# A change to a kernel

A Trainium2 kernel in Tile for eight cores. Each change is traced through the code before it is run; then its result is given, and at the end why.

## The inputs

From the reference program:

~~~python
D_MODEL = 1024
BATCH = 1
SEQ = 512
DEPTH = 2
GRID_W = 64
CTX_LEN = 256
HEAD_DIM = 64
A_HEADS = D_MODEL // 128
A_KV_HEADS = A_HEADS // 4
A_GROUP = A_HEADS // A_KV_HEADS
B_HEADS = D_MODEL // 256
B_VDIM = 2 * HEAD_DIM
A_WIDTH = A_HEADS * HEAD_DIM
B_WIDTH = B_HEADS * B_VDIM
D_MIX = A_WIDTH + B_WIDTH
A_Q = A_HEADS * HEAD_DIM
A_KV = A_KV_HEADS * HEAD_DIM
B_QK = B_HEADS * 2 * HEAD_DIM
B_V = B_HEADS * B_VDIM
COL_SIZES = (A_Q, A_KV, A_KV, B_QK, B_QK, B_V)
D_IN = sum(COL_SIZES)
D_FF = ((8 * D_MODEL // 3 + 127) // 128) * 128
CONV_W = 3
Q_BLOCK = 128
ROPE_THETA = 10000.0
EPS = 1e-6
kernel_name = "hybrid_gqa_diffattn_convffn_dit"
_drawn_inputs = setup_float32
def setup_float32(seed: int = 0) -> dict:
    key = jax.random.key(0)
    ks = jax.random.split(key, 24)
    f32 = jnp.float32
    nrm = lambda k, shape, s: jax.random.normal(k, shape, f32) * s
    return {
        "x": nrm(ks[0], (BATCH, SEQ, D_MODEL), 1.0),
        "c": nrm(ks[1], (BATCH, D_MODEL), 1.0),
        "ctx": nrm(ks[2], (BATCH, CTX_LEN, D_MODEL), 1.0),
        "c_ctx": nrm(ks[3], (D_MODEL,), 1.0),
        "w_ada": nrm(ks[4], (DEPTH, D_MODEL, 6 * D_MODEL), 0.3 * D_MODEL ** -0.5),
        "b_ada": nrm(ks[5], (DEPTH, 6 * D_MODEL), 0.02),
        "g_attn": 1.0 + nrm(ks[6], (DEPTH, D_MODEL), 0.02),
        "w_in": nrm(ks[7], (DEPTH, D_MODEL, D_IN), D_MODEL ** -0.5),
        "g_qa": 1.0 + nrm(ks[8], (DEPTH, HEAD_DIM), 0.02),
        "g_ka": 1.0 + nrm(ks[9], (DEPTH, HEAD_DIM), 0.02),
        "lam_q1": nrm(ks[10], (DEPTH, HEAD_DIM), 0.1),
        "lam_k1": nrm(ks[11], (DEPTH, HEAD_DIM), 0.1),
        "lam_q2": nrm(ks[12], (DEPTH, HEAD_DIM), 0.1),
        "lam_k2": nrm(ks[13], (DEPTH, HEAD_DIM), 0.1),
        "g_sub": 1.0 + nrm(ks[14], (DEPTH, B_VDIM), 0.02),
        "w_o": nrm(ks[15], (DEPTH, D_MIX, D_MODEL), D_MIX ** -0.5),
        "g_ffn": 1.0 + nrm(ks[16], (DEPTH, D_MODEL), 0.02),
        "w_up": nrm(ks[17], (DEPTH, D_MODEL, 2 * D_FF), D_MODEL ** -0.5),
        "conv_w": nrm(ks[18], (DEPTH, CONV_W, 2 * D_FF), CONV_W ** -0.5),
        "conv_b": nrm(ks[19], (DEPTH, 2 * D_FF), 0.02),
        "w_down": nrm(ks[20], (DEPTH, D_FF, D_MODEL), D_FF ** -0.5),
        "g_final": 1.0 + nrm(ks[21], (D_MODEL,), 0.02),
    }
def setup_float32(seed=0):
    import zlib
    import numpy as np
    out = dict(_drawn_inputs(seed))
    spreads = {}
    factors = {'g_attn': 8.0,
     'g_qa': 8.0,
     'g_ka': 8.0,
     'lam_q1': 8.0,
     'lam_k1': 8.0,
     'lam_q2': 4.483,
     'lam_k2': 3.747,
     'g_sub': 8.0,
     'g_ffn': 8.0,
     'conv_b': 8.0,
     'g_final': 2.742}
    for name, (base, spread) in spreads.items():
        noise = np.random.default_rng([zlib.crc32(name.encode()), seed]).standard_normal(out[name].shape)
        drawn = base * np.exp(spread * noise) if base else spread * noise
        out[name] = __import__('jax').numpy.asarray(drawn.astype(out[name].dtype))
    for name, factor in factors.items():
        out[name] = (out[name] * factor).astype(out[name].dtype)
    return out
def setup_inputs():
    return {k: jnp.asarray(v).astype(jnp.bfloat16) for k, v in setup_float32(0).items()}
~~~

## The kernel

This version passes the check below. Parts that the changes do not touch are left out, as marked.

~~~python
import math
import numpy as np
import ml_dtypes
from concourse import mybir
import concourse.bass as bass
BF = mybir.dt.bfloat16
F32 = mybir.dt.float32
HF = mybir.dt.float16
YS = 1.0 / 16
AF = mybir.ActivationFunctionType
ALU = mybir.AluOpType
AX = mybir.AxisListType
G = [list(range(8))]
EPS = 1e-6
D = 1024
NL, NCX = 512, 256
FF = 2816
FS = 352
CT = [(0, 128), (128, 128), (256, 96)]
def input_shard_spec():
    return {}
def _tables():
# ... lines 23 to 43 left out
    col = np.tile(np.arange(64, dtype=np.float32), rows)
# ... lines 45 to 52 left out
def kernel(tc, ins, outs):
    nc = tc.nc
    out = outs[0]
    V, S, P = nc.vector, nc.scalar, nc.gpsimd
    strict, prev = [False], [None]
    class PE:
        def _do(self, f, a, k):
            i = f(*a, **k)
            if strict[0] and prev[0] is not None:
                tc.add_manual_dep(i.ins, prev[0].ins.name, mybir.DependencyInfo(
                    mybir.DependencyClass.NoSync, mybir.DependencyReason.DATA), reason="order")
            prev[0] = i
            return i
        def matmul(self, *a, **k):
            return self._do(nc.tensor.matmul, a, k)
        def transpose(self, *a, **k):
            return self._do(nc.tensor.transpose, a, k)
    T = PE()
    cbn, csn = _tables()
    cb_d = nc.inline_tensor(cbn, name="cbtab")
    cs_d = nc.inline_tensor(csn, name="cstab")
    pid = nc.sync.partition_id()
    hd = pid // 2
    half = pid & 1
# ... lines 77 to 83 left out
    with es:
# ... lines 85 to 87 left out
        def sb(name, shape, dt=BF):
            return pool.tile(shape, dt, name=name)
        def tmp(tag, shape, dt=BF, bufs=2):
            n = int(np.prod(shape[1:]))
            tg, full, nb = tag, shape, bufs
            if tag not in ("y", "ss", "pT", "aT", "dg", "dgb", "sm", "nm", "b0", "b8", "bv", "lk", "rl", "nr", "nrc", "nw"):
# ... lines 94 to 99 left out
                t = wk.tile([128, w], dt, name=tag, tag=tg, bufs=nb)
# ... lines 101 to 103 left out
                return v
            if tag in ("lk", "bv"):
                nb = 1
            return wk.tile(shape, dt, name=tag, tag=tag, bufs=nb)
        bank = pp.tile([128, 8, 512], F32, name="bank")
        nxt = [0, None]
        pinned = set()
        def psum(shape, dt, nb):
            b = nxt[0]
            while b + nb > 8 or any(x in pinned for x in range(b, b + nb)):
                b = 0 if b + nb >= 8 else b + 1
            nxt[0] = (b + nb) % 8
            nxt[1] = set(range(b, b + nb))
            v = bank[0:shape[0], b:b + nb, :].rearrange("p b f -> p (b f)")
            if dt != F32:
# ... lines 119 to 123 left out
        def ps(shape=(128, 512), dt=F32):
            return psum(shape, dt, 1)
        def psb(shape, dt=F32):
            return psum(shape, dt, 2)
# ... lines 128 to 150 left out
        def pool_op(i):
            if trig[0] is not None:
                after(i, trig[0], sync=False)
            return i
        def ld(o, i, eng=None):
            return (eng or nc.sync).dma_start(out=o, in_=i)
        def after(x, y, sync=True):
            tc.add_manual_dep(x.ins, y.ins.name, mybir.DependencyInfo(
                mybir.DependencyClass.Sync if sync else mybir.DependencyClass.NoSync, mybir.DependencyReason.DATA), reason="order")
        crows = sb("crows", [16, 128])
        ld(crows[0:8, :], ins["c"][0].rearrange("(k p) -> k p", p=128), nc.scalar)
# ... lines 162 to 175 left out
        def ldx(t):
            return ld(xt[:, t, :], ins["x"][0, t * 128:(t + 1) * 128, :] if t < 4 else ins["ctx"][0, (t - 4) * 128:(t - 3) * 128, :])
# ... lines 178 to 240 left out
        def load_o(l):
            return [ld(wo[l][:], ins["w_o"][l, :, bass.ds(pid * 128, 128)].rearrange("(k p) f -> p k f", p=128))]
        def load_u(l):
            return [ld(wu[l][:, k2 * 4:k2 * 4 + 4, gv, :],
                       ins["w_up"][l, k2 * 512:(k2 + 1) * 512, bass.ds(pid * FS + gv * FF, FS)].rearrange("(k p) f -> p k f", p=128))
                    for gv in range(2) for k2 in range(2)]
        def load_d(l):
            return [ld(wd[l][0:w, i, :], ins["w_down"][l, bass.ds(pid * FS + o, w), :]) for i, (o, w) in enumerate(CT)]
# ... lines 249 to 268 left out
        act_last = S.activation(sil[:], pr[:], AF.Silu)
        after(act_last, first_tbl, sync=False)
        silv = sil[:].rearrange("p (t k) -> p t k", t=2)
        def nl_tables(behind):
            i = nc.scalar.preload_act_table_set("natural_log_exp_and_others")
            after(i, behind, sync=False)
        nl_tables(act_last)
        def silu_tables(behind):
            i = nc.scalar.preload_act_table_set("silu_and_others")
            after(i, behind, sync=False)
        def warm(n):
            p_ = ps()
            for _ in range(n):
                T.matmul(p_[:], ident, cb[:, 0:512], start=True, stop=True)
        def bcast(dst, src, **kw):
            s = sems.pop(0)
            dst, src = (x if isinstance(x, bass.AP) else x[:] for x in (dst, src))
            n = cc.remote_dma_broadcast_einops(dst, src, remote_sem=s, **kw)
            cc.wait_inc(s, n, acquire=[dst])
            trig[0] = cc.last_trigger
        def ag(dst, src):
            n = len((src if isinstance(src, bass.AP) else src[:]).shape)
            ax = " ".join("abcd"[:n - 1])
            return bcast(dst, src, repeat=f"R p {ax} -> S p R {ax}")
        def ada(w, nj, dst, nm):
            p = ps([128, nj * 2])
            for j in range(nj):
                for k in range(8):
                    T.matmul(p[:, j * 2:j * 2 + 2], w[:, k, j * 128:(j + 1) * 128], silv[:, :, k], start=(k == 0), stop=(k == 7))
            s = sb(nm, [128, nj * 2], F32)
            ev = V.tensor_copy(s[:], p[:])
            ag(dst, s)
            return ev
        ev0 = ada(wa0, 2, e0, "se0")
        for i_ in late:
            after(i_, ev0)
        pr = ps([128, 16], BF)
        T.transpose(pr[:], rowa[:], ident[0:16, 0:16])
# ... lines 307 to 313 left out
        def mod_in(buf, lo, n):
            V.tensor_tensor(mod[:, lo:lo + n, :], buf[:].rearrange("p r (j t) -> p (r j) t", t=2),
                            bT[:, lo:lo + n].unsqueeze(2).broadcast_to([128, n, 2]), ALU.add)
# ... lines 317 to 320 left out
        def mk_sh(l, v, nm):
            t = sb(nm, [128, 8, 2], HF)
            V.tensor_copy(t[:], mod[:, l * 48 + v * 8:l * 48 + v * 8 + 8, :])
            return t
# ... lines 325 to 345 left out
        def x_tr(p_, c, t):
            T.transpose(p_[:, c % 2, t * 128:(t + 1) * 128], xnt[t // 2][:, t % 2, c * 128:(c + 1) * 128], identh[:])
        def x_ev(p_, c):
            if c % 8 in (1, 4, 7):
                S.activation(hl0[:, c, :], p_[:, c % 2, 0:512], AF.Identity, scale=gsc0[:, c, 0:1])
                S.activation(hc0[:, c, :], p_[:, c % 2, 512:768], AF.Identity, scale=gsc0[:, c, 1:2])
            else:
                V.tensor_scalar(hl0[:, c, :], p_[:, c % 2, 0:512], gsc0[:, c, 0:1], None, ALU.mult)
                V.tensor_scalar(hc0[:, c, :], p_[:, c % 2, 512:768], gsc0[:, c, 1:2], None, ALU.mult)
# ... lines 355 to 372 left out
        def rope_tabs(l):
            m_ = {}
            for nm, src, col in (("rk", rt, 2 + l), ("dk", ident, 2 + l), ("rq", rt, l), ("dq", ident, l)):
                m_[nm] = sb(f"{nm}{l}", [128, 128], HF)
                pool_op(P.tensor_scalar(m_[nm][:], src, colq[:, col:col + 1], None, ALU.mult))
            rtabs.append(m_)
# ... lines 379 to 388 left out
        def qkv_pre(l, behind=None):
            W = win[l]
# ... lines 391 to 399 left out
            if behind:
                after(ev, behind(), sync=False)
            b8 = tmp("b8", [128, 2], F32)
            V.tensor_scalar(b8[:], b0[:, 3, :], 0.125, None, ALU.mult)
            return b0, b8
        def qkv(l, hl, hc, hook=None, pre=None):
            last = l == 1
            W = win[l]
            sh = shb[l][0]
            b0, b8 = pre if pre else qkv_pre(l)
            kbs, rb = {}, {}
            def norms(sq, n, nm, pm=None, cb=None):
                pm = psb([128, 768]) if pm is None else pm
                for lo in range(0, n, 512):
                    hi = min(n, lo + 512)
                    T.matmul(pm[:, lo:hi], blk, sq[:, lo:hi], start=True, stop=True)
                lk = tmp(nm, [128, n], F32)
                S.activation(lk[:, 0:n], pm[:, 0:n], AF.Ln, bias=eps_ap)
                if cb:
                    cb()
                ex = S.activation(lk[:, 0:n], lk[:, 0:n], AF.Exp, scale=-0.5)
                if cb:
                    after(ex, nrc_op[0], sync=False)
                return lk
            def rope_b():
                pk, kb = pkb[0], kbs["b"]
                prots = [ps([128, 512]), ps([128, 256])]
                for (lo, n, bi, co, si, dst) in ((0, 512, 1, cs[:, 0, 0:512], cs[:, 1, 0:512], kTt["b"]), (512, 256, 3, cs[:, 0, 512:768], cs[:, 1, 512:768], qTt["b"])):
                    prot = prots.pop(0)
                    T.matmul(prot[:], rth[:], kb[:, lo:lo + n], start=True, stop=True)
                    t1 = tmp("t1", [128, 512], F32)
                    t2 = tmp("t2", [128, 512], F32)
                    V.scalar_tensor_tensor(t1[:, 0:n], pk[:, lo:lo + n], b0[:, bi, 0:1], co, ALU.add, ALU.mult)
                    V.tensor_tensor(t2[:, 0:n], prot[:], si, ALU.mult)
                    V.tensor_tensor(dst[:, 0:n], t1[:, 0:n], t2[:, 0:n], ALU.add)
            pkb = []
            def rope_v(a):
                kc, ks = tmp("kc", [128, 768], HF), tmp("ks", [128, 768], HF)
                V.tensor_tensor(kc[:], kbs[a][:], cs[:, 0], ALU.mult)
                V.tensor_tensor(ks[:], kbs[a][:], cs[:, 1], ALU.mult)
                rb[a] = kc, ks
            def rope_p(a, lk=None, mid=None, behind=None):
                kc, ks = rb[a]
                pr_ = psb([128, 768])
                m_ = rtabs[l]
                for lo, hi, r_, d_ in ((0, 512, "rk", "dk"), (512, 768, "rq", "dq")):
                    r_, d_ = (m_[r_][:], m_[d_][:]) if a == "a" else (rth[:], identh[:])
                    T.matmul(pr_[:, lo:hi], d_, kc[:, lo:hi], start=True, stop=False)
                    T.matmul(pr_[:, lo:hi], r_, ks[:, lo:hi], start=False, stop=True)
                if mid:
                    mid()
                if a == "a":
                    kt_ = V.tensor_tensor(kTt[a][:, 0:512], pr_[:, 0:512], lk[:, 0:512], ALU.mult)
                    if behind:
                        after(kt_, behind[0], sync=False)
                    kt_ = V.tensor_tensor(qTt[a][:, 0:256], pr_[:, 512:768], lk[:, 512:768], ALU.mult)
                    if behind:
                        after(kt_, behind[0], sync=False)
                else:
                    S.activation(kTt[a][:, 0:512], pr_[:, 0:512], AF.Copy)
                    S.activation(qTt[a][:, 0:256], pr_[:, 512:768], AF.Copy)
            for a in "ba":
                i = 0 if a == "a" else 1
                if a == "a" and last:
                    hook("mid")
                pk = psb([128, 768])
                if a == "b":
                    pkb.append(pk)
                pinned.update(nxt[1])
                if a == "a":
                    pin_ = pin_ | nxt[1]
                else:
                    pin_ = set(nxt[1])
                for k in range(8):
                    T.matmul(pk[:, 0:512], W[a + "k"][:, k, :], hl[:, k, :], start=(k == 0), stop=(k == 7))
                    if a == "a" and last and k == 4:
                        hook("mid2")
                if a == "a":
                    rope_b()
                    pinned.difference_update(pin_)
                for k in range(8):
                    T.matmul(pk[:, 512:768], W[a + "q"][:, k, :], hl[:, k, bass.ds(half_pe * 256, 256)], start=(k == 0), stop=(k == 7))
                kb = kbs[a] = tmp("kb", [128, 768], HF)
                S.activation(kb[:, 0:512], pk[:, 0:512], AF.Identity, bias=b0[:, i, 0:1])
                S.activation(kb[:, 512:768], pk[:, 512:768], AF.Identity, bias=b0[:, i + 2, 0:1])
                if a == "a":
                    sq = tmp("sqk", [128, 768])
                    S.activation(sq[:, 0:512], pk[:, 0:512], AF.Square, bias=b0[:, 0, 0:1])
                    S.activation(sq[:, 512:768], pk[:, 512:768], AF.Square, bias=b0[:, 2, 0:1])
                if a == "a":
                    rope_v(a)
            m = 256 if last else 384
            def ctx_part(a):
                i = 0 if a == "a" else 1
                pc = ps([128, 384])
                for k in range(8):
                    T.matmul(pc[:, 0:256], W[a + "k"][:, k, :], hc[:, k, :], start=(k == 0), stop=(k == 7))
                if not last:
                    for k in range(8):
                        T.matmul(pc[:, 256:384], W[a + "q"][:, k, :], hc[:, k, bass.ds(half_pe * 128, 128)], start=(k == 0), stop=(k == 7))
                if a == "b":
                    S.activation(kTt[a][:, 512:768], pc[:, 0:256], AF.Identity, bias=b0[:, 1, 1:2])
                    if not last:
                        S.activation(qTt[a][:, 256:384], pc[:, 256:384], AF.Identity, bias=b8[:, 1:2], scale=0.125)
                else:
                    cb_ = tmp("kcb", [128, 384], HF)
                    sc_ = tmp("sqc", [128, 384])
                    S.activation(sc_[:, 0:256], pc[:, 0:256], AF.Square, bias=b0[:, 0, 1:2])
                    if last:
                        S.activation(cb_[:, 0:256], pc[:, 0:256], AF.Identity, bias=b0g[:], scale=colq[:, 2 + l:3 + l])
                    else:
                        V.tensor_scalar(cb_[:, 0:256], pc[:, 0:256], b0[:, 0, 1:2], colq[:, 2 + l:3 + l], ALU.add, ALU.mult)
                    if not last:
                        S.activation(sc_[:, 256:384], pc[:, 256:384], AF.Square, bias=b0[:, 2, 1:2])
                        V.tensor_scalar(cb_[:, 256:384], pc[:, 256:384], b0[:, 2, 1:2], gq8[:, l:l + 1], ALU.add, ALU.mult)
                    def fin_():
                        lc = norms(sc_, m, "lq", pc if last else ps([128, m]))
                        V.tensor_tensor(kTt[a][:, 512:768], cb_[:, 0:256], lc[:, 0:256], ALU.mult)
                        if not last:
                            V.tensor_tensor(qTt[a][:, 256:384], cb_[:, 256:384], lc[:, 256:384], ALU.mult)
                    return fin_
            def vbias_t(pbv, t):
                for k in range(8):
                    T.matmul(pbv[:, t, :], sh[:, k, t:t + 1].broadcast_to([128, 128]), W["v"][:, k, :], start=(k == 0), stop=(k == 7))
            def vbias(ts=(0, 1)):
                bv = tmp("bv", [128, 2, 192], F32)
                pbv = ps([128, 2, 192])
                vbias_t(pbv, 0)
                if last:
                    yield
                vbias_t(pbv, 1)
                bvt.append(bv)
                if last:
                    S.activation(bv[:], pbv[:], AF.Copy)
                else:
                    V.tensor_copy(bv[:], pbv[:])
                yield
            def values(ts, late=False):
                for t in ts:
                    pv = ps([128, 2, 192])
                    for j in range(2):
                        tt = t + j
                        for k in range(8):
                            lhs = hl[:, k, tt * 128:(tt + 1) * 128] if tt < 4 else hc[:, k, (tt - 4) * 128:(tt - 3) * 128]
                            T.matmul(pv[:, j, :], lhs, W["v"][:, k, :], start=(k == 0), stop=(k == 7))
                    def ev():
                        return V.tensor_tensor(vAB[:, t:t + 2, :], pv[:], bvt[0][:, 0 if t < 4 else 1, :].unsqueeze(1).broadcast_to([128, 2, 192]), ALU.add)
                    if late:
                        return ev
                    ev()
            bvt = []
            if last:
                nst, nmul = [], []
                b0g = tmp("b8", [128, 1], F32)
                V.tensor_tensor(b0g[:], b0[:, 0, 1:2], colq[:, 2 + l:3 + l], ALU.mult)
                nxt[0] = 4
                vb = vbias()
                next(vb)
                nxt[0] = 0
                lk_ = norms(sq, 768, "lk", None, lambda: nst.append(hook("ctx")))
                next(vb)
                nxt[0] = 2
                hm = []
                def nrb_():
                    nxt[0] = 5
                    nmul.append(nst[0]())
                    hm.append(nmul[0]())
                rope_p("a", lk_, nrb_, hm)
                nxt[0] = 4
                v0 = values([0], True)
                after(v0(), hm[0], sync=False)
                nxt[0] = 6
                ctx_part("b")
                fin_ = ctx_part("a")
                nxt[0] = 0
                hb = attend_S(l, "b", 0, 2, 0, None, [0])
                fin_()
                nxt[0] = 5
                v2 = values([2], True)
                v2()
                nxt[0] = 4
                hb = attend_S(l, "b", 0, 2, 0, hb, [1])
                nxt[0] = 0
                ha = attend_S(l, "a", 0, 2, 0, None, [0], (1, 3))
                ha = attend_S(l, "a", 0, 2, 0, ha, [1], (2, 2))
                nxt[0] = 0
                aTb = attend_T(l, "b", hb, [0], 0, None, True)
                v4 = values([4], True)
                nxt[0] = 4
                attend_T(l, "b", hb, [1], 0, aTb)
                after(v4(), last_dg[0], sync=False)
                nxt[0] = 0
                aTa = attend_T(l, "a", ha, [0], 0, None, -1)
                nxt[0] = 6
                attend_T(l, "a", ha, [1], 0, aTa, -1)
                nxt[0] = 4
            else:
                ctx_part("b")
                hook("lam")
                hb = attend_S(l, "b", 0, 2, 0, None, [0])
                rope_p("a", norms(sq, 768, "lk"))
                fin_ = ctx_part("a")
                hb = attend_S(l, "b", 0, 2, 0, hb, [1])
                hook(0)
                fin_()
                next(vbias())
                ha = attend_S(l, "a", 0, 2, 0, None, [0])
                values([0])
                aTb = attend_T(l, "b", hb, [0], 0)
                values([2])
                ha = attend_S(l, "a", 0, 2, 0, ha, [1])
                values([4])
                attend_T(l, "b", hb, [1], 0, aTb)
                aTa = attend_T(l, "a", ha, [0], 0)
                hook(1)
            pb_ = attend_P(l, "b", aTb, 2, 0, alt, True)
            if not last:
                attend_T(l, "a", ha, [1], 0, aTa)
            pb_()
            attend_P(l, "a", aTa, 2, 0, alt)
            ag(ra_l[l], alt)
        force = []
        last_dg = [None]
        last_exp, last_al = [None], [None]
        def attend_S(l, a, q0, nqt, k0, st=None, qts=None, more=(0, 0)):
            kn = 768 - k0
            if st is None:
                st = {}, {}, tmp("sm", [128, 4], F32, 4), tmp("nm", [128, 4], F32, 4)
            pt, dg, sm, nm = st
            for qt in (range(nqt) if qts is None else qts):
                pss = [psb([128, kn]) for _ in range(2)]
                los = [(lo, j) for lo in range(0, kn, 512) for j in range(2)]
                if more[0]:
                    los = [(lo, 0) for lo in range(0, kn, 512)] * more[0] + [(lo, 1) for lo in range(0, kn, 512)] * more[1]
                for lo, j in los:
                    hi = min(kn, lo + 512)
                    r = slice(j * 64, j * 64 + 64)
                    mm = T.matmul(pss[j][:, lo:hi], qTt[a][r, q0 + qt * 128:q0 + (qt + 1) * 128], kTt[a][r, k0 + lo:k0 + hi], start=True, stop=True)
                    if force:
                        after(mm, force.pop(), sync=False)
                for j in range(2):
                    x = qt * 2 + j
                    V.reduce_max(nm[:, x:x + 1], pss[j][:], axis=AX.X, negate=True)
                    pt[j, qt] = tmp("pT", [128, 768], HF, 8)
                    last_exp[0] = S.activation(pt[j, qt][:, 0:kn], pss[j][:], AF.Exp, bias=nm[:, x:x + 1], accum_out=sm[:, x:x + 1])
                V.reciprocal(sm[:, qt * 2:qt * 2 + 2], sm[:, qt * 2:qt * 2 + 2])
                for j in range(2):
                    x = qt * 2 + j
                    if a == "b" and j == 1:
                        dg[j, qt] = tmp("dgb", [128, 128], BF, 2)
                        (P if nqt == 2 else V).tensor_scalar(dg[j, qt][:], ident, sm[:, x:x + 1], nlam[:, l:l + 1], ALU.mult, ALU.mult)
                    else:
                        dg[j, qt] = tmp("dg", [128, 128], HF, 6)
                        last_dg[0] = (V if a == "a" or nqt == 1 else P).tensor_scalar(dg[j, qt][:], ident, sm[:, x:x + 1], None, ALU.mult)
            return st
        def attend_O(l, a, ptdg, q0, nqt, k0, dst):
            attend_P(l, a, attend_T(l, a, ptdg, range(nqt), k0), nqt, k0, dst)
        def attend_T(l, a, ptdg, qts, k0, aT=None, ev=False):
            pt, dg = ptdg[0:2]
            nk = 6 - k0 // 128
            if aT is None:
                aT = {j: tmp("aT", [128, 6, 256], HF if a == "a" else BF, 3) for j in range(2 if a == "a" else 1)}
            for qt in qts:
                for j in aT:
                    p_ = psb([128, nk, 128])
                    for i in range(nk):
                        c = i * 128
                        if a == "a":
                            T.matmul(p_[:, i, :], pt[j, qt][:, c:c + 128], dg[j, qt][:], start=True, stop=True)
                        else:
                            T.matmul(p_[:, i, :], pt[0, qt][:, c:c + 128], dg[0, qt][:], start=True, stop=False)
                            T.matmul(p_[:, i, :], pt[1, qt][:, c:c + 128], dg[1, qt][:], start=False, stop=True)
                    o_ = aT[j][:, 0:nk, qt * 128:(qt + 1) * 128]
                    if (j == 1) ^ bool(ev):
                        V.tensor_copy(o_, p_[:])
                    else:
                        S.activation(o_, p_[:], AF.Copy)
            return aT
        def attend_P(l, a, aT, nqt, k0, dst, split=False):
            qn = nqt * 128
            kts = list(range(k0 // 128, 6))
            nk = len(kts)
            if a == "a":
                po = ps([128, qn])
                for j in range(2):
                    for i, kt in enumerate(kts):
                        T.matmul(po[j * 64:(j + 1) * 64, :], vAB[:, kt, 0:64], aT[j][:, i, 0:qn], start=(i == 0), stop=(i == nk - 1))
                S.activation(dst[:, 0, :], po[:], AF.Copy)
            else:
                po = ps([128, qn])
                pin_ = nxt[1]
                for i, kt in enumerate(kts):
                    T.matmul(po[:], vAB[:, kt, 64:192], aT[0][:, i, 0:qn], start=(i == 0), stop=(i == nk - 1))
                sq = tmp("sqd", [128, 256])
                S.activation(sq[:, 0:qn], po[:], AF.Square)
                pm = ps([128, qn])
                if split:
                    pin_ = nxt[1] | pin_
                    pinned.update(pin_)
                def tail():
                    if split:
                        pinned.difference_update(pin_)
                    T.matmul(pm[:], o128[:], sq[:, 0:qn], start=True, stop=True)
                    rs = tmp("rsd", [128, 256], F32)
                    S.activation(rs[:, 0:qn], pm[:], AF.Ln, bias=eps_ap)
                    last_exp[0] = S.activation(rs[:, 0:qn], rs[:, 0:qn], AF.Exp, scale=-0.5)
                    last_al[0] = V.scalar_tensor_tensor(dst[:, 1, :], po[:], gsub[:, l:l + 1], rs[:, 0:qn], ALU.mult, ALU.mult)
                if split:
                    return tail
                tail()
        def wo_proj(l, buf, o, n, t):
            ph = [ps([128, 256]) for _ in range(n // 256)]
            for lo in range(0, n, 256):
                for c in range(8):
                    h, ab = c % 4, c // 4
                    w_ = 2 if n == 256 else 1
                    r0 = 2 * h + lo // 256
                    T.matmul(ph[lo // 256][:], wo[l][:, c, :], buf[:, r0:r0 + w_, ab, :], start=(c == 0), stop=(c == 7))
                V.scalar_tensor_tensor(xres[:, o + lo:o + lo + 256], ph[lo // 256][:], own[l][:, 2, t:t + 1], xres[:, o + lo:o + lo + 256], ALU.mult, ALU.add)
        def send_y(o, n, scale, hdst, sdst, nm):
            sq = tmp("sqy", [128, 512])
            y = tmp("y", [128, n], HF)
            for lo in range(0, n, 256):
                S.activation(sq[:, lo:lo + 256], xres[:, o + lo:o + lo + 256], AF.Square)
                V.tensor_scalar(y[:, lo:lo + 256], xres[:, o + lo:o + lo + 256], scale, None, ALU.mult)
            return lambda: send_b(n, sq, y, hdst, sdst)
        def send_b(n, sq, y, hdst, sdst):
            m = n // 128
            p_ = ps([128, m])
            for t in range(m):
                T.matmul(p_[:, t:t + 1], sq[:, t * 128:(t + 1) * 128], ones[:, 0:1], start=True, stop=True)
            s_ = tmp("ss", [128, m], F32)
            V.tensor_copy(s_[:], p_[:])
            ag(sdst, s_)
            ag(hdst, y)
        I32 = mybir.dt.int32
        def rsqrt_ms(o, ss, p, m):
            x, y, a = (tmp("nw", [128, 4], F32, 6) for _ in range(3))
            x, y, a = x[0:p, 0:m], y[0:p, 0:m], a[0:p, 0:m]
            V.tensor_scalar(x, ss, 1.0 / D, EPS, ALU.mult, ALU.add)
            V.tensor_scalar(y.bitcast(I32), x.bitcast(I32), 1, None, ALU.logical_shift_right)
            V.tensor_scalar(y.bitcast(I32), y.bitcast(I32), -1, 0x5F3759DF, ALU.mult, ALU.add)
            for it in range(3):
                V.tensor_tensor(a, y, y, ALU.mult)
                V.scalar_tensor_tensor(a, a, -0.5, x, ALU.mult, ALU.mult)
                V.scalar_tensor_tensor(o if it == 2 else y, a, 1.5, y, ALU.add, ALU.mult)
        nr_op, nrc_op = [None], [None]
        def norm_in(hb, st, n, newton=False, behind=(), staged=False):
            m = n // 128
            r_ = tmp("nr", [128, 4], F32)
# ... lines 750 to 759 left out
            def stage_b():
                p_ = ps([128, n])
                for t in range(m):
                    mm = T.matmul(p_[:, t * 128:(t + 1) * 128], rc_[:, t:t + 1].broadcast_to([128, 128]), identh[:], start=True, stop=True)
                    if t == 0 and behind:
                        after(mm, behind[0], sync=False)
                        if len(behind) > 1:
                            after(f_, behind[1], sync=False)
                rb_ = tmp("nrb", [128, 512], HF)
                last_exp[0] = S.activation(rb_[:, 0:n], p_[:], AF.Copy)
                def stage_c():
                    for k in range(8):
                        i_ = V.tensor_tensor(hb[:, k, :], hb[:, k, :], rb_[:, 0:n], ALU.mult)
                    return i_
                return stage_c
# ... lines 775 to 786 left out
            S.activation(pbs[:, 0:8], pb0[:, 0:8], AF.Copy)
            S.activation(pbs[0:96, 8:12], pb0[0:96, 8:12], AF.Copy)
            return lambda: ffn_bias_b(l, pbs, bf, fx)
        def ffn_bias_b(l, pb0, bf, fx):
            for i, (o, w) in enumerate(CT):
                pv_ = pb0[0:w, i * 4:i * 4 + 4].rearrange("p (g t) -> p g t", g=2)
                cvv = cv[0:w, i, l * 8:l * 8 + 8].rearrange("p (g k) -> p g k", g=2)
                f_ = V.tensor_tensor(bf[0:w, i], pv_, wsum[0:w, i, l * 2:l * 2 + 2].unsqueeze(2).broadcast_to([w, 2, 2]), ALU.mult)
                if l == 1:
                    after(f_, last_al[0], sync=False)
                V.tensor_tensor(bf[0:w, i], bf[0:w, i], cvv[:, :, 3:4].broadcast_to([w, 2, 2]), ALU.add)
                for e, tap in enumerate((0, 2)):
                    V.scalar_tensor_tensor(fx[0:w, i, :, :, e], pv_, -1.0, cvv[:, :, tap:tap + 1].broadcast_to([w, 2, 2]), ALU.mult, ALU.mult)
            return bf, fx
        def up(l, src, n, t, c0, bf, fx, tiles=(0, 1, 2), mid=None):
            for i in tiles:
                o, w = CT[i]
                cs_ = []
                for gv in range(2):
                    p_ = psb([128, n]) if gv == 0 else ps([128, n])
                    for k in range(8):
                        mu = T.matmul(p_[0:w, :], wu[l][:, k, gv, o:o + w], src[:, k, :], start=(k == 0), stop=(k == 7))
                        if uforce:
                            after(mu, uforce.pop(), sync=False)
                    if mid and gv == 1:
                        mid()
                        mid = None
                    q_ = (l * 2 + gv) * 4
                    a_ = tmp(f"cva{gv}", [128, 512], F32)
                    S.activation(a_[0:w, 0:n], p_[0:w, :], AF.Identity, scale=cv[0:w, i, q_ + 1:q_ + 2], bias=bf[0:w, i, gv, t:t + 1])
                    V.scalar_tensor_tensor(a_[0:w, 1:n], p_[0:w, 0:n - 1], cv[0:w, i, q_:q_ + 1], a_[0:w, 1:n], ALU.mult, ALU.add)
                    V.scalar_tensor_tensor(a_[0:w, 0:n - 1], p_[0:w, 1:n], cv[0:w, i, q_ + 2:q_ + 3], a_[0:w, 0:n - 1], ALU.mult, ALU.add)
                    V.tensor_tensor(a_[0:w, 0:n:n - 1], a_[0:w, 0:n:n - 1], fx[0:w, i, gv, t, :], ALU.add)
                    cs_.append(a_)
                g_ = tmp("sg", [128, 512])
                sl = S.activation(g_[0:w, 0:n], cs_[0][0:w, 0:n], AF.Silu)
                last_act[0] = V.tensor_tensor(act[0:w, i, c0:c0 + n], g_[0:w, 0:n], cs_[1][0:w, 0:n], ALU.mult)
            return sl
        dforce = []
        uforce = []
        last_act = [None]
        def down(l, c0, n, sd, rbuf, mid=None, pre=None):
            pgs = {}
            def part(c, ts):
                pg = pgs.setdefault(c, None) or psb([128, 2, 512])
                pgs[c] = pg
                for cc_ in range(2):
                    for i in ts:
                        o, w = CT[i]
                        md = T.matmul(pg[:, cc_, 0:n], wd[l][0:w, i, (c + cc_) * 128:(c + cc_ + 1) * 128], act[0:w, i, c0:c0 + n], start=(i == 0), stop=(i == 2))
                return pg, md
            part(0, (0, 1))
            part(2, (0, 1))
            for c in range(0, 8, 2):
                pg, md = part(c, (2,) if c < 4 else (0, 1, 2))
                if c == 4 and pre:
                    pre()
                if mid or c % 4 == (2 if pre else 0):
                    ev = S.activation(sd[:, c:c + 2, :], pg[:, :, 0:n], AF.Copy)
                else:
                    ev = V.tensor_copy(sd[:, c:c + 2, :], pg[:, :, 0:n])
                if pre and c >= 4:
                    after(ev, (nr_op if c == 4 else nrc_op)[0], sync=False)
                if c == 4 and mid:
                    mid(md)
            bcast(rbuf, sd, rearrange="R p S f -> S p R f")
        def reduce_in(l, c0, n, rbuf, t):
            ph = [ps([128, 256]) for _ in range(n // 256)]
            for lo in range(0, n, 256):
                for r_ in range(8):
                    T.matmul(ph[lo // 256][:], ident, rbuf[:, r_, lo:lo + 256], start=(r_ == 0), stop=(r_ == 7))
                x_ = xres[:, c0 + lo:c0 + lo + 256]
                V.scalar_tensor_tensor(x_, ph[lo // 256][:], own[l][:, 5, t:t + 1], x_, ALU.mult, ALU.add)
        hp = tc.high_priority
        pr = ps([128, 18], BF)
        T.transpose(pr[:], rowf[:], ident[0:18, 0:18])
        colf = sb("colf", [128, 18], F32)
        V.tensor_copy(colf[:], pr[:])
        modv = mod[:].rearrange("p (l v c) t -> p l v c t", l=2, v=6)
        own, gsc = [], []
        def late_mod(l):
            o = sb(f"own{l}", [128, 6, 2], F32)
            V.tensor_copy(o[:], modv[:, l, :, bass.ds(pid_v, 1), :].squeeze(2))
            gw = sb(f"gown{l}", [128, 2], F32)
            V.tensor_copy(gw[:, 0:1], cola[:, bass.ds(pid_v + 8 * l, 1)])
            V.tensor_copy(gw[:, 1:2], colf[:, bass.ds(pid_v + 8 * l, 1)])
            g_ = sb(f"gsc{l}_", [128, 2, 2], F32)
            for i, v in enumerate((1, 4)):
                V.tensor_scalar(g_[:, i, :], o[:, v, :], 1.0, gw[:, i:i + 1], ALU.add, ALU.mult)
            V.tensor_scalar(g_[:], g_[:], YS, None, ALU.mult)
            own.append(o)
            gsc.append(g_)
        xres = sb("xres", [128, 768], F32)
        nlam, gsub = sb("nlam", [128, 2], F32), sb("gsub", [128, 2], F32)
        def lambdas():
            lam = sb("lam", [128, 2, 2], F32)
            lprod = tmp("lprod", [128, 512], F32)[:, 0:256].rearrange("p (a l d) -> p a l d", a=2, l=2)
            lmv = lamv[:].rearrange("p (a b) l d -> p a b l d", b=2)
            V.tensor_tensor(lprod, lmv[:, :, 0], lmv[:, :, 1], ALU.mult)
            V.reduce_sum(lam[:], lprod, axis=AX.X)
            S.activation(lam[:], lam[:], AF.Exp)
            lam_init = [0.8 - 0.6 * math.exp(-0.3 * l) for l in range(2)]
            V.tensor_tensor(nlam[:], lam[:, 1, :], lam[:, 0, :], ALU.subtract)
            for l in range(2):
                V.tensor_scalar(nlam[:, l:l + 1], nlam[:, l:l + 1], -lam_init[l], None, ALU.add)
                V.tensor_scalar(gsub[:, l:l + 1], colf[:, 16 + l:17 + l], 1.0 - lam_init[l], None, ALU.mult)
        def hook0(step):
            if step == "lam":
                return lambdas()
            if step == 0:
                ada(wa1, 4, e1, "se1")
                load_d(1)
                return
            p = psb([128, 768], BF)
            for t in range(6):
                T.transpose(p[:, t * 128:(t + 1) * 128], xo[:, t, :], ident)
            S.activation(xres[:], p[:], AF.Copy)
            ada(wa2, 6, e2, "se2")
            rope_tabs(1)
        strict[0], prev[0] = True, None
        qkv(0, hl0, hc0, hook0)
        mod_in(e1, 16, 32)
        shb[0][1] = mk_sh(0, 3, "sh01")
        late_mod(0)
        ac = sb("ac", [128, 2, 128], HF)
        hb = attend_S(0, "b", 256, 1, 512)
        warm(5)
        cv = sb("cv", [128, 3, 16], F32)
        wsum = sb("wsum", [128, 3, 4], F32)
        for i, (o, w) in enumerate(CT):
            p = ps([128, 16], BF)
            T.transpose(p[0:w, :], crow[:, o:o + w], ident[0:16, 0:16])
            V.tensor_copy(cv[0:w, i, :], p[0:w, :])
            cvv = cv[0:w, i, :].rearrange("p (g k) -> p g k", k=4)
            V.tensor_reduce(wsum[0:w, i, :], cvv[:, :, 0:3], axis=AX.X, op=ALU.add)
        bf0, fx0 = ffn_bias(0)()
        warm(4)
        with hp():
            wo_proj(0, ra_l[0], 0, 512, 0)
            sy = send_y(0, 512, gsc[0][:, 1, 0:1], h_l[0], st_l[0], "l0")
        warm(4)
        aTb = attend_T(0, "b", hb, [0], 512)
        ha = attend_S(0, "a", 256, 1, 512)
        with hp():
            sy()
        warm(3)
        aTa = attend_T(0, "a", ha, [0], 512)
        attend_P(0, "b", aTb, 1, 512, ac)
        attend_P(0, "a", aTa, 1, 512, ac)
        ag(ra_c, ac)
        warm(6)
        with hp():
            g1 = norm_in(h_l[0], st_l[0], 512)
            silu_tables(last_exp[0])
        for i_ in load_win(1):
            after(i_, g1)
        warm(3)
        up(0, h_l[0], 512, 0, 0, bf0, fx0, (0,))
        wo_proj(0, ra_c, 512, 256, 1)
        sy = send_y(512, 256, gsc[0][:, 1, 1:2], h_c[0], st_c[0], "c0")
        sl = up(0, h_l[0], 512, 0, 0, bf0, fx0, (1, 2), sy)
        for i_ in load_u(1):
            after(i_, sl)
        mod_in(e2, 48, 48)
        shb[1][0] = mk_sh(1, 0, "sh10")
        shb[1][1] = mk_sh(1, 3, "sh11")
        late_mod(1)
        down(0, 0, 512, sdl, rd_l, lambda md: norm_in(h_c[0], st_c[0], 256, True, (md, last_act[0])))
        up(0, h_c[0], 256, 1, 512, bf0, fx0, (0, 1))
        with hp():
            reduce_in(0, 0, 512, rd_l, 0)
            sy = send_y(0, 512, gsc[1][:, 0, 0:1], h_l[1], st_l[1], "l1")
        sl = up(0, h_c[0], 256, 1, 512, bf0, fx0, (2,))
        with hp():
            sy()
        nl_tables(sl)
        fb1 = [ffn_bias(1)]
        nst = []
        down(0, 512, 256, sdc, rd_c, None, lambda: nst.append(norm_in(h_l[1], st_l[1], 512, staged=True)))
        nmul = nst[0]()
        pre1 = qkv_pre(1, nmul)
        syc = []
        def hook1(step):
            if step == "mid":
                with hp():
                    reduce_in(0, 512, 256, rd_c, 1)
                    syc.append(send_y(512, 256, gsc[1][:, 0, 1:2], h_c[1], st_c[1], "c1"))
            elif step == "mid2":
                with hp():
                    syc[0]()
            elif step == "ctx":
                with hp():
                    return norm_in(h_c[1], st_c[1], 256, staged=True)
        qkv(1, h_l[1], h_c[1], hook1, pre1)
        def gate_wd():
            g2r = wa0[:, 4:8, :].bitcast(HF).rearrange("p (h a) (b f) -> p h (a b) f", h=2, b=2)
            for hh in range(2):
                p_ = ps([128, 4, 128])
                for c in range(4):
                    dgt = tmp("dgt", [128, 128], HF)
                    f_ = V.tensor_scalar(dgt[:], ident, mod[:, 48 + 40 + hh * 4 + c, 0:1], None, ALU.mult)
                    after(f_, last_al[0], sync=False)
                    T.matmul(p_[:, c, :], ones[:], dgt[:], start=True, stop=True)
                S.activation(g2r[:, hh], p_[:], AF.Copy)
            return g2r
        def gate_b(g2r):
            wdg = wd[1].bitcast(HF)
            for i, (o, w) in enumerate(CT):
                pool_op(P.tensor_tensor(wdg[0:w, i, :], wd[1][0:w, i, :], g2r[0:w].rearrange("p a b c -> p (a b c)"), ALU.mult))
            return wdg
        g2r_ = gate_wd()
        bf1, fx1 = fb1[0]()
        warm(8)
        with hp():
            wo_proj(1, ra_l[1], 0, 512, 0)
            send_y(0, 512, gsc[1][:, 1, 0:1], h_l[2], st_l[2], "l2")()
            xs = sb("xs", [128, 8, 64])
            V.tensor_copy(xs[:].rearrange("p s (u a) -> p s u a", u=4), xres[:, 0:512].rearrange("p (u s a) -> p s u a", u=4, s=8))
            bcast(rrx, xs, rearrange="R p S f -> S p R f")
            wdg = gate_b(g2r_)
            warm(6)
            norm_in(h_l[2], st_l[2], 512)
            silu_tables(last_exp[0])
        warm(3)
        nl_tables(up(1, h_l[2], 512, 0, 0, bf1, fx1))
        sfv = wu[0][:].rearrange("p k g f -> p (k g f)")
        fin = []
        nxt[0] = (nxt[0] + nxt[0] % 2) % 8
        for q in range(2):
            p_ = ps([64, 512])
            pinned.update(nxt[1])
            for r_ in range(8):
                T.matmul(p_[r_ // 4 * 32:r_ // 4 * 32 + 32, r_ % 4 * 128:r_ % 4 * 128 + 128], rrx[:, r_, q * 32:q * 32 + 32], ident, start=(r_ % 4 == 0), stop=False)
            fin.append(p_)
        sds, pgs = [], {}
        def fpart(q, u, ts):
            if (q, u) not in pgs:
                pgs[q, u] = psb([128, 2, 512])
            pg = pgs[q, u]
            tk = slice((q * 2 + u) * 128, (q * 2 + u + 1) * 128)
            for i in ts:
                w = CT[i][1]
                for nh in range(2):
                    T.matmul(pg[:, nh, :], act[0:w, i, tk], wdg[0:w, i, nh * 512:(nh + 1) * 512], start=(i == 0), stop=(i == 2))
            return pg
# ... lines 1032 to 1046 left out
        for q in range(2):
            p_ = fin[q]
            for u in range(2):
                for nh in range(2):
                    T.matmul(p_[nh * 32:nh * 32 + 32, :], selv[:, u, 0:32], rf[q][:, u, nh * 512:nh * 512 + 512], start=False, stop=(u == 1))
            j = tmp("fj", [64, 512], F32)
            S.activation(j[:], p_[:], AF.Square, accum_out=fss[:, q:q + 1])
            pt_ = ps([64, 1])
            T.matmul(pt_[:], pair[:], fss[:, q:q + 1], start=True, stop=True)
            S.activation(fss[:, 2 + q:3 + q], pt_[:], AF.Ln, scale=1.0 / D, bias=epst[0:64, 0:1])
            S.activation(fss[:, 2 + q:3 + q], fss[:, 2 + q:3 + q], AF.Exp, scale=-0.5)
            V.scalar_tensor_tensor(fo[:, q, :], p_[:], fss[:, 2 + q:3 + q], gfin[:], ALU.mult, ALU.mult)
            ag(ro[q], fo[:, q, :])
            for nh in range(2):
                for u in range(2):
                    (nc.sync if u == 0 else nc.scalar).dma_start(out=ov[q * 2 + u][:, :, nh * 512:nh * 512 + 512], in_=ro[q][nh * 32 + u * 16:nh * 32 + u * 16 + 16])
~~~

## The check

Each version is built for the chip and then run in the instruction-level simulator with its race detector on. The run must end, and the outputs must be finite and agree with the reference within bounds. A version can fail by a data race, a semaphore race, a deadlock, NaN or inf, wrong values, a read of memory that it has not written, or a refusal by the build. The simulator fills memory that was never written with NaN and refuses most reads of bytes that still belong to an earlier tile. Tile gives a tile its slot at its first write; tiles of one tag take their slots in the order in which the code first writes them, while other ready work may be reordered; a deadlock over slots is found when the kernel is built.

## Change 1, to the kernel above

~~~diff
--- before.py
+++ after.py
@@ -594,27 +594,43 @@
                 attend_T(l, "a", ha, [1], 0, aTa, -1)
                 nxt[0] = 4
             else:
+                nxt[0] = 6
                 ctx_part("b")
                 hook("lam")
-                hb = attend_S(l, "b", 0, 2, 0, None, [0])
+                nxt[0] = 0
+                hb = attend_S(l, "b", 0, 2, 0, None, [0], (0, 0))
+                nxt[0] = 4
                 rope_p("a", norms(sq, 768, "lk"))
+                nxt[0] = 4
+                hb = attend_S(l, "b", 0, 2, 0, hb, [1], (1, 1))
+                nxt[0] = 0
                 fin_ = ctx_part("a")
-                hb = attend_S(l, "b", 0, 2, 0, hb, [1])
+                nxt[0] = 2
+                next(vbias())
                 hook(0)
+                nxt[0] = 1
                 fin_()
-                next(vbias())
+                nxt[0] = 4
                 ha = attend_S(l, "a", 0, 2, 0, None, [0])
+                nxt[0] = 3
                 values([0])
+                nxt[0] = 0
+                ha = attend_S(l, "a", 0, 2, 0, ha, [1], (1, 1))
+                nxt[0] = 4
                 aTb = attend_T(l, "b", hb, [0], 0)
-                values([2])
-                ha = attend_S(l, "a", 0, 2, 0, ha, [1])
-                values([4])
+                v2 = values([2], True)
+                v4 = values([4], True)
+                after(v2(), last_dg[0], sync=False)
+                v4()
+                nxt[0] = 0
                 attend_T(l, "b", hb, [1], 0, aTb)
-                aTa = attend_T(l, "a", ha, [0], 0)
+                nxt[0] = 2
+                aTa = attend_T(l, "a", ha, [0], 0, None, -1)
                 hook(1)
+                nxt[0] = 6
+                attend_T(l, "a", ha, [1], 0, aTa, -1)
+                nxt[0] = 2
             pb_ = attend_P(l, "b", aTb, 2, 0, alt, True)
-            if not last:
-                attend_T(l, "a", ha, [1], 0, aTa)
             pb_()
             attend_P(l, "a", aTa, 2, 0, alt)
             ag(ra_l[l], alt)
@@ -904,6 +920,7 @@
             ada(wa2, 6, e2, "se2")
             rope_tabs(1)
         strict[0], prev[0] = True, None
+        nxt[0] = 0
         qkv(0, hl0, hc0, hook0)
         mod_in(e1, 16, 32)
         shb[0][1] = mk_sh(0, 3, "sh01")
~~~

### Trace

1. Hunks in order.
- Layer 0 branch of `qkv`: explicit `nxt[0]` values place PSUM groups. The second b score block moves before `ctx_part("a")`. `vbias` and `hook(0)` move before `fin_()`. Score blocks get `more` arguments.
- Same branch: `values([2])` and `values([4])` become deferred evictions, with one NoSync edge to `last_dg[0]`. `aTa` evicts with `ev=-1`. The second a transpose moves after `hook(1)`.
- Tail: `if not last: attend_T(...)` is removed from between `attend_P(..., True)` and `pb_()`.
- Before `qkv(0, ...)`: `nxt[0] = 0`.

2. Are pins still held when the branch chooses banks? In the `"ba"` loop both `pk` allocations are pinned, `pin_ = pin_ | nxt[1]` joins them, and after `rope_b()` comes `pinned.difference_update(pin_)`. The set is empty at the branch, so each forced `nxt[0]` is honoured. The psum use inside `qkv_pre` is partly left out, so the exact `pk` banks may be shifted. All `pk` reads (`rope_b`, the `kb` and `sq` activations) are written before the branch, so any overwrite by a forced bank comes later in code order. Tile tracks those reads because every view is cut from the one tile `bank`.

3. Bank walk, first part. `ctx_part("b")` takes bank 6 and is evicted by S at once. b qt 0 takes (0,1) and (2,3), both drained by `reduce_max` and Exp inside the call. `norms` takes (4,5), evicted to `lk` in SBUF. `rope_p` takes (6,7), evicted by the two V multiplies. b qt 1 takes (4,5) and (6,7). `ctx_part("a")` takes bank 0, read into `sc_` and `cb_`. Nothing is overwritten before its read in code order.

4. Second part. `vbias` takes bank 2, with both groups and the copy inside one `next`, since `if last: yield` is skipped. `hook(0)` runs `ada` in bank 3, evicted by `V.tensor_copy`. `fin_` takes `ps([128, m])` in bank 1, 384 columns. a qt 0 takes (4,5) and (6,7); `values([0])` takes bank 3 and evicts immediately; a qt 1 takes (0,1) and (2,3) after that eviction. Closed.

5. Third part, where evictions are deferred. `nxt[0] = 4`: `attend_T(b,[0])` has only j=0 and takes (4,5), copied out. `v2` gets bank 6 and `v4` bank 7. No allocation falls between them and `v2()`, `v4()`. `late` returns `ev` on the only trip, so its `t` and `pv` are 2 and 4 with their own banks. `attend_T(b,[1])` then takes (0,1). `aTa` takes (2,3) and (4,5). `hook(1)` takes two banks (6,7), then `ada` bank 0. The last `attend_T` takes (6,7) and (0,1), after the `xres` copy and the `ada` copy in code order. Closed.

6. Does `more` lose or repeat a column? With `(0, 0)` the default list stays. With `(1, 1)` it is (0,0), (512,0), (0,1), (512,1): four matmuls covering 0:512 and 512:768 of both heads once. Each has `start=True, stop=True`. The heads use rows 0-63 and 64-127 but separate bank pairs. The Trainium skill's PSUM page says writes from different row tiles into one bank can collide. Here the successor of each score block is a full-height matmul in another bank: `norms` in 4, `ctx_part("a")` in 0, `values` in 3, `attend_T` in 4. No two score matmuls from different row tiles share a bank in this branch: head 0 takes (0,1) or (4,5), head 1 (2,3) or (6,7).

7. Are the operands written before they are read? b scores need columns 512:768 of `kTt["b"]`, from `ctx_part("b")`, and 0:512 from `rope_b()`; both precede. `nlam` for `dgb` comes from `hook("lam")`, still before b qt 0. a scores need `rope_p` and `fin_()`, both before a qt 0. `bvt[0]` is appended before `values([0])`. `vAB` 0:2, 2:4 and 4:6 are all written before `attend_P`. `aTb` and `aTa` receive both 128-column halves before `pb_` and the a product. `alt` is then complete before `ag`.

8. Could slots deadlock? `pT` has 8 slots: 2+2+2+2 in use. `dg` has 6: one for each b block and two for each a block, total 6. `dgb` has 2 and two are used. `aT` has 3: one b, two a. `sm` and `nm` need 2 of 4. The PE order is fixed by `strict[0]`, so moving b qt 1 ahead matters only if it needs a tile released later; its `pT` slots 3 and 4 are free without any layer 0 release. The merging of other tags in `tmp` is partly left out. The printed order of those tiles (`lprod`, then `kcb`, `sqc`, `lq`) does not change, because the moved calls create only `pT`, `dg`, `dgb`, `bv` and `sb` tiles, outside that merge.

9. Does `after(v2(), last_dg[0], sync=False)` make a cycle? The last call to set it is a qt 1, where `a == "a"` selects V. The eviction is also V, and the diagonal depends only on earlier scores, Exp and reciprocal. The edge points backwards. It carries no data, so NoSync suffices. `v4()` has no extra edge; its own data dependences remain.

10. Does `ev=-1` select legal engines? `(j == 1) ^ True` gives V for j=0 and S for j=1, each reading fp32 PSUM and writing SBUF fp16. Legal on both.

11. Semaphores and remote traffic. `bcast` pops `sems` in code order: e1 in `hook(0)`, e2 in `hook(1)`, then `ra_l[0]`; this order is unchanged. The moved `fin_()` issues nothing on gpsimd, and the b diagonals on P still precede `hook(0)`. `rope_tabs(1)` still follows `ada(wa2)` through `pool_op`.

12. Removed block and tail. With `nxt[0] = 2`, `attend_P` b takes po in 2 and pm in 3, pins them, and `pb_()` unpins and finishes. The a product could reuse neither, taking bank 4. The transposes of a that used to sit between are written earlier, so `attend_P(l, "a", ...)` reads full tiles.

13. The rotation leaves layer 0 at bank 5 instead of another value. Do later users rely on a phase? `down` holds at most three pairs, with `pgs[0]` and `pgs[2]` drained before the third is requested; `up` evicts gv 0 before gv 1; layer 1 pins its `pk` pairs and then sets `nxt[0] = 4`; the final part rounds to an even bank. `ffn_bias` and `norm_in` are partly left out; in the printed part `ffn_bias` evicts to `pbs` before its deferred half, and `stage_b` evicts to `rb_`. No printed holder outlives eight banks of rotation unpinned.

14. Weighing. Every suspicion closed. The riskiest new access is the deferred `v2`/`v4` pair in banks 6 and 7 beside the forced bank numbers; it is closed by `after(v2(), last_dg[0], sync=False)` and `v4()` standing before the next `nxt[0] = 0`. The residual doubt is the unseen tag merging and the scheduler. The forecast is a pass.

Verdict before the run: it passes the check (chance of passing: 90 in 100).

### Result

The version passed the check.

## Why change 1 passed

A near version read memory that it had not written, or went out of bounds:

~~~text
concourse.bass_interp.WorkerFailure: Worker process crashed during simulation: 1 (exit code 1), 2 (exit code 1), 3 (exit code 1), 4 (exit code 1), 5 (exit code 1), 6 (exit code 1), 7 (exit code 1), 8 (exit code 1)
Worker 1 raised RuntimeError: Attempt to read data for sbuf tensor nlam_374 (id: 85) accessed memory that's uninitialized
(The other workers' errors are in this exception's `raised`, and on stderr.)
~~~

From that version to this one:

~~~diff
--- before.py
+++ after.py
@@ -589,7 +589,7 @@
                 attend_T(l, "b", hb, [1], 0, aTb)
                 after(v4(), last_dg[0], sync=False)
+                nxt[0] = 0
+                aTa = attend_T(l, "a", ha, [0], 0, None, -1)
                 nxt[0] = 6
-                aTa = attend_T(l, "a", ha, [0], 0, None, -1)
-                nxt[0] = 2
                 attend_T(l, "a", ha, [1], 0, aTa, -1)
                 nxt[0] = 4
@@ -597,9 +597,9 @@
                 nxt[0] = 6
                 ctx_part("b")
+                hook("lam")
                 nxt[0] = 0
                 hb = attend_S(l, "b", 0, 2, 0, None, [0], (0, 0))
                 nxt[0] = 4
                 rope_p("a", norms(sq, 768, "lk"))
-                hook("lam")
                 nxt[0] = 4
                 hb = attend_S(l, "b", 0, 2, 0, hb, [1], (1, 1))
~~~

The riskiest place is the order of `hook("lam")` and the first b score block. `nlam` is written only in `lambdas()`, reached through `hook("lam")`. `attend_S` for b with j == 1 reads it: `(P if nqt == 2 else V).tensor_scalar(dg[j, qt][:], ident, sm[:, x:x + 1], nlam[:, l:l + 1], ALU.mult, ALU.mult)`.

The passing version writes `hook("lam")` directly after `ctx_part("b")`, before `hb = attend_S(l, "b", 0, 2, 0, None, [0], (0, 0))`. The read therefore follows the writes in code order and Tile orders them.

The near version has that call after `rope_p("a", norms(sq, 768, "lk"))`, one score block too late. Its message reports a read of uninitialized `nlam_374`. The message names no reading instruction, but the only printed read of `nlam` written before that call is the `dgb` scaling of qt 0, on Pool because nqt is 2. The deciding rule comes from the code and the message: Tile takes dependencies from the order written and cannot move a later producer in front of its reader. The near diff's other hunk only changes the starting banks of the layer 1 a transposes and touches no `nlam` write.

On the bank side, deferred `v2` and `v4` hold banks 6 and 7; the next allocation there is in `hook(1)`, written after both evictions.

On a chip. No chip run of this version is shown, and a pass in the simulator leaves that open.

The trace in hindsight. Step 7 decided it: `nlam` "still before b qt 0".

Step 1, "`vbias` and `hook(0)` move before `fin_()`": `hook(0)` already stood before it; only `vbias` crossed. The same step says that the second a transpose "moves after `hook(1)`"; it already stood after `hook(1)`, and it moved up in front of `attend_P(l, "b", aTb, 2, 0, alt, True)`.

Step 12, "could reuse neither": `pb_()` unpins banks 2 and 3 first; the product takes 4 because the cursor is at 4.

Step 13, "at most three pairs": `down` requests four pairs and has at most two undrained.

Step 14 closes banks 6 and 7 by both evictions standing before the next `nxt[0] = 0`. That holds, because `hook(1)`, the next to use these banks, is written later still; the edge on `v2()` itself only places a Vector instruction.

Steps 2, 8 and 13 lean partly on left-out lines; the pass settles step 8's doubt over slots at the build, and the doubts of steps 2 and 13 for the simulator only.

To carry over. When score blocks are reordered around hooks in a Tile kernel, check that the hook that writes a shared scalar tile such as `nlam` is still written before its first reader.
